# A change to a kernel

A Trainium2 kernel in raw Bass. Each change is traced through the code before it is run; then its result is given, and at the end why.

## The inputs

From the reference program:

~~~python
D_MODEL = 1024
BATCH = 1
SEQ = 512
DEPTH = 1
HEAD_DIM = 64
DSA_HEADS = 8
DSA_Q_RANK = 256
DSA_KV_RANK = 128
IDX_HEADS = 4
IDX_DIM = 64
DSA_TOPK_MAX = 256
MOBA_HEADS = 8
MOBA_BLOCK = 256
MOBA_TOPK = 3
D_FF = 2816
N_MOD = 9
DSA_Q_CHUNK = 128
MOBA_Q_CHUNK = 16
EPS = 1e-6
DSA_WIDTH = DSA_HEADS * HEAD_DIM
MOBA_WIDTH = MOBA_HEADS * HEAD_DIM
IN_SPLITS = (DSA_Q_RANK, DSA_KV_RANK, IDX_DIM, IDX_HEADS, MOBA_WIDTH, MOBA_WIDTH, MOBA_WIDTH, D_MODEL, D_MODEL)
IN_WIDTH = DSA_Q_RANK + DSA_KV_RANK + IDX_DIM + IDX_HEADS + 3 * MOBA_WIDTH + 2 * D_MODEL
kernel_name = "hybrid_dsa_moba_macaron_adaln"
_drawn_inputs = setup_inputs
def setup_inputs(seed: int = 0) -> dict:
    key = jax.random.key(seed)
    ks = jax.random.split(key, 32)
    def nrm(k, shape, scale):
        return jax.random.normal(k, shape, jnp.float32) * scale
    def gain(k, shape):
        return 1.0 + 0.02 * jax.random.normal(k, shape, jnp.float32)
    L = DEPTH
    return {
        "x": nrm(ks[0], (BATCH, SEQ, D_MODEL), 1.0),
        "c": nrm(ks[1], (BATCH, D_MODEL), 1.0),
        "w_ada": nrm(ks[2], (L, D_MODEL, N_MOD * D_MODEL), 0.1 * D_MODEL ** -0.5),
        "b_ada": nrm(ks[3], (L, N_MOD * D_MODEL), 0.01),
        "g_ffn1": gain(ks[4], (L, D_MODEL)),
        "w1_ffn1": nrm(ks[5], (L, D_MODEL, D_FF), D_MODEL ** -0.5),
        "w3_ffn1": nrm(ks[6], (L, D_MODEL, D_FF), D_MODEL ** -0.5),
        "w2_ffn1": nrm(ks[7], (L, D_FF, D_MODEL), D_FF ** -0.5),
        "g_mix": gain(ks[8], (L, D_MODEL)),
        "w_in": nrm(ks[9], (L, D_MODEL, IN_WIDTH), D_MODEL ** -0.5),
        "g_cq": gain(ks[10], (L, DSA_Q_RANK)),
        "g_ckv": gain(ks[11], (L, DSA_KV_RANK)),
        "g_kidx": gain(ks[12], (L, IDX_DIM)),
        "b_kidx": nrm(ks[13], (L, IDX_DIM), 0.01),
        "w_uq": nrm(ks[14], (L, DSA_Q_RANK, DSA_HEADS, HEAD_DIM), DSA_Q_RANK ** -0.5),
        "w_qidx": nrm(ks[15], (L, DSA_Q_RANK, IDX_HEADS, IDX_DIM), DSA_Q_RANK ** -0.5),
        "w_uk": nrm(ks[16], (L, DSA_KV_RANK, DSA_HEADS, HEAD_DIM), DSA_KV_RANK ** -0.5),
        "w_uv": nrm(ks[17], (L, DSA_KV_RANK, DSA_HEADS, HEAD_DIM), DSA_KV_RANK ** -0.5),
        "w_proj_dsa": nrm(ks[18], (L, DSA_WIDTH, D_MODEL), DSA_WIDTH ** -0.5),
        "w_proj_moba": nrm(ks[19], (L, MOBA_WIDTH, D_MODEL), MOBA_WIDTH ** -0.5),
        "w_out": nrm(ks[20], (L, D_MODEL, D_MODEL), D_MODEL ** -0.5),
        "g_ffn2": gain(ks[21], (L, D_MODEL)),
        "w1_ffn2": nrm(ks[22], (L, D_MODEL, D_FF), D_MODEL ** -0.5),
        "w3_ffn2": nrm(ks[23], (L, D_MODEL, D_FF), D_MODEL ** -0.5),
        "w2_ffn2": nrm(ks[24], (L, D_FF, D_MODEL), D_FF ** -0.5),
        "g_final": gain(ks[25], (D_MODEL,)),
    }
def setup_inputs(seed=0):
    import zlib
    import numpy as np
    out = dict(_drawn_inputs(seed))
    spreads = {}
    factors = {'g_ffn1': 2.668, 'g_ckv': 8.0, 'b_kidx': 2.989, 'g_ffn2': 7.078, 'g_final': 2.799}
    for name, (base, spread) in spreads.items():
        noise = np.random.default_rng([zlib.crc32(name.encode()), seed]).standard_normal(out[name].shape)
        drawn = base * np.exp(spread * noise) if base else spread * noise
        out[name] = __import__('jax').numpy.asarray(drawn.astype(out[name].dtype))
    for name, factor in factors.items():
        out[name] = (out[name] * factor).astype(out[name].dtype)
    return out
~~~

## The kernel

This version passes the check below. Parts that the changes do not touch are left out, as marked.

~~~python
from contextlib import ExitStack
import concourse.bass as bass
from concourse import mybir
F32 = mybir.dt.float32
F32R = mybir.dt.float32r
ALU = mybir.AluOpType
ACT = mybir.ActivationFunctionType
AX = mybir.AxisListType
P = 128
SEQ = 512
D_MODEL = 1024
D_FF = 2816
# ... lines 13 to 17 left out
KD = D_MODEL // P
KF = D_FF // P
KH = KF // 2
QT = SEQ // P
HP = HEADS // 2
N_MOD = 9
# ... lines 24 to 30 stand in the diff
U_MERGE = 92
U_OUT = 100
# ... lines 33 to 42 left out
def build_layer(nc, x_in, c_in, w_ada, b_ada, g_ffn1, w1_ffn1, w3_ffn1, w2_ffn1, g_mix, w_in, g_cq, g_ckv,
# ... lines 44 to 46 left out
    with ctx:
        base = -(-nc.sbuf_base // 64) * 64
        def at(name, shape, offset, dt=F32):
            return nc.alloc_sbuf_tensor_at(name, [P] + shape, dt, offset=base + offset)
# ... lines 51 to 54 left out
        xT = at("xT", [KD, SEQ], 45056)
        h_hi = at("h_hi", [KD, SEQ], 61440, F32R)
        h_lo = at("h_lo", [KD, SEQ], 77824, F32R)
        big = 94208
        g_hi = at("g_hi", [KF, SEQ], big, F32R)
        g_lo = at("g_lo", [KF, SEQ], big + 45056, F32R)
        y_hi = [None, h_hi, at("y2_hi", [KD, SEQ], big + 16384, F32R)]
        y_lo = [None, h_lo, at("y2_lo", [KD, SEQ], big + 61440, F32R)]
        tmp = at("tmp", [4, SEQ], big + 90112)
        nrm = at("nrm", [4, SEQ], big + 81920)
        ada = at("ada", [2, KD, 2 * P], big + 98304)
        part = [at(f"part{q}", [KD, P], big + 98304 + 8192 * q + 4096) for q in range(2)]
# ... lines 67 to 108 left out
        lat_r = at("lat_r", [2, SEQ], big + 108544)
        kn = at("kn", [QT, P], big + 112640)
# ... lines 111 to 116 stand in the diff
        cols = at("cols", [P], msc + 1024)
        rows = at("rows", [P], big + 81920)
# ... lines 119 to 121 left out
        mods = at("mods", [N_MOD * KD], msc + 2560)
        c_act = at("c_act", [KD], msc + 2880)
        a_mul = at("a_mul", [3, KD], msc + 2944)
# ... lines 125 to 139 left out
        ps = ctx.enter_context(nc.psum_tensor("ps", [P, 8, SEQ], F32))
        B_SUM, B_MOD, B_ADA, B_Y = 4, 5, 6, 6
        U0_BANK = (6, 7, 2, 3)
        FIN_BANK = (6, 7, 3, 2)
        def sem(name):
            return ctx.enter_context(nc.semaphore(name))
# ... lines 146 to 153 left out
        raw2_in = [sem(f"raw2_in{b}") for b in range(2)]
        hi_done = sem("hi_done")
        lo_done = sem("lo_done")
        unit_done = sem("unit_done")
        silu_done = sem("silu_done")
        g_done = sem("g_done")
        ghi_done = sem("ghi_done")
        glo_done = sem("glo_done")
        x_done = sem("x_done")
# ... lines 163 to 171 left out
        u_done = sem("u_done")
        hhi_done = sem("hhi_done")
        hlo_done = sem("hlo_done")
        ada0_in = [[sem(f"ada0_in{r}_{half}") for half in range(2)] for r in range(GROUPS)]
        ada_in = [sem(f"ada_in{b}") for b in range(2)]
# ... lines 177 to 250 left out
        sq_dve = sem("sq_dve")
        first_acc = sem("first_acc")
# ... lines 253 to 258 stand in the diff
        w_dn = [ktiles(w2_ffn1[0]), ktiles(w2_ffn2[0])]
        w_in_v, w_out_v = ktiles(w_in[0]), ktiles(w_out[0])
        w_pd_v, w_pm_v = ktiles(w_proj_dsa[0]), ktiles(w_proj_moba[0])
        w_ada_v = ktiles(w_ada[0])
        def nk_of(u):
            return KH if U_DOWN[0] <= u < U_LAT or u >= U_DOWN[1] else KD
        N_UNITS = U_DOWN[1] + 2 * KD
        def done(u):
            return u + 1 + SPL
        def split(u):
            return u + 1 + RAW
        def load_unit(sp, u, j, first, second, nk):
            sp.wait_ge(lo_done, split(U_LAT - (2 if j < 2 else 1)) if u < U_LAT + 4 else u + 1)
            dst = raw[j][:, 0:nk * P].rearrange("p (k n) -> p k n", k=nk)
# ... lines 273 to 278 left out
        def raw2_view(b, nk):
            return raw2[b][:, 0:nk * 2 * P].rearrange("p (k n) -> p k n", k=nk)
        def load_pair(sp, u, b, w, col, k0, nk):
            sp.wait_ge(lo_done, u - 2 + 1 + RAW)
            sp.dma_start(raw2_view(b, nk), w[:, k0:k0 + nk, bass.ds(col, 2 * P)]).then_inc(raw2_in[b], 16)
# ... lines 284 to 287 left out
        def tiles_of(w, nk):
            return w[:, 0:nk * P].rearrange("p (k n) -> p k n", k=nk)
        ROUNDS = U_LAT // 4
        ROUNDS_MIX = (U_UP[1] - U_LAT) // 4
        def split_hi(act, f, u4, j, nk):
# ... lines 293 to 299 stand in the diff
        def split_lo(dve, f, u4, j, nk):
            dve.wait_ge(hi_done, 4 * u4 + j + 1)
            nc.vector.tensor_tensor(tiles_of(w_lo[j % SPL], nk), raw_of(f, j, nk), tiles_of(w_hi[j % SPL], nk).bitcast(F32),
                                    ALU.subtract).then_inc(lo_done, 1)
        def ffn_of(u):
            return 0 if u < U_LAT else 1 if u >= U_UP[1] else None
        def hi_u(act, u):
            if u < N_UNITS:
                split_hi(act, ffn_of(u), u // 4, u % 4, nk_of(u))
        def lo_u(dve, u):
            if u < N_UNITS:
                split_lo(dve, ffn_of(u), u // 4, u % 4, nk_of(u))
        def mm3(bank, j, kk, rhs_hi, rhs_lo, start, stop):
            return passes(bank, w_hi[j % SPL][:, kk * P:(kk + 1) * P], w_lo[j % SPL][:, kk * P:(kk + 1) * P],
                          rhs_hi, rhs_lo, start, stop)
# ... lines 315 to 318 left out
        def unit(bank, j, rhs_hi, rhs_lo, nk=KD, k0=0, start=True, stop=True):
            for kk in range(nk):
                last = mm3(bank, j, kk, rhs_hi[:, k0 + kk, :], rhs_lo[:, k0 + kk, :],
                           start and kk == 0, stop and kk == nk - 1)
            return last
# ... lines 324 to 336 left out
        def pe_keep_busy(count, bank=B_MOD):
# ... lines 338 to 342 left out
        def dve_diag(dve, dst, r, done_sem, count):
            nc.vector.reciprocal(r, r).then_inc(rstd_done, 1)
            dve.wait_ge(rstd_done, count)
            nc.vector.tensor_tensor(dst.rearrange("p (t n) -> p t n", t=QT), ident[:, :].unsqueeze(1).broadcast_to([P, QT, P]),
                                    r.unsqueeze(2).broadcast_to([P, QT, P]), ALU.mult).then_inc(done_sem, 1)
        def act_y(act, n, k):
            nc.scalar.activation(y_hi[n][:, k, :], xT[:, k, :], ACT.Copy, scale=a_mul[:, n, k:k + 1]).then_inc(y_hi_done, 1)
        def dve_y(dve, n, k):
# ... lines 351 to 362 stand in the diff
            dve_diag(dve, tmp[:, 3, :], rtok[:, :], diag_done, n + 1 + (2 if n == 2 else 0))
# ... lines 364 to 378 left out
        def act_h(act, n, u):
            act.wait_ge(sum_done, n)
            nc.scalar.activation(rtok[:, :], ps[:, B_SUM, 0:QT], ACT.Sqrt, bias=eps[:, :], scale=1.0 / D_MODEL).then_inc(sqrt_done, 1)
            if n == 2:
                act_warm(act, ACT.Silu)
            for k in range(KD):
                act.wait_ge(u_done, KD * n + k + 1)
                if n == 1 and k < KD - 1:
# ... lines 387 to 393 stand in the diff
                if k == 3:
                    hi_u(act, u + 3)
            hi_u(act, u + 4)
        def load_rows(eng, vectors):
# ... lines 398 to 418 stand in the diff
                pe.wait_ge(ada_red, reduced)
            for r in range(2):
                last = nc.tensor.transpose(ps[:, B_ADA + b, r * P:(r + 1) * P], ada[:, b, 0, r * P:(r + 1) * P], ident[:, :])
            last.then_inc(ada_used, 1)
        def dve_ada_sums(dve, p, b):
            dve.wait_ge(ada_used, p + 1)
            nc.vector.tensor_reduce(mods[:, bass.ds(2 * p + ADA_FIRST, 2)],
                                    ps[:, B_ADA + b, 0:2 * P].rearrange("p (c n) -> p c n", c=2),
                                    AX.X, ALU.add).then_inc(ada_red, 1)
        def pe_first_pair(pe, u, ready, at_, bank=0):
# ... lines 429 to 488 left out
        def pe_ffn(pe, f):
            def up(i, j):
                pe.wait_ge(lo_done, U_UP[f] + 4 * i + j + 1 + RAW)
                if j % 2 == 0 and not (isinstance(i, int) and i == 1 and j == 0):
                    pe.wait_ge(g_done, KF * f + 2 * i + j // 2 + 1)
                unit(j, j, h_hi, h_lo).then_inc(unit_done, 1)
            if f == 0:
                for j in range(4):
                    pe.wait_ge(lo_done, U_UP[f] + 4 + j + 1 + RAW)
                    if j == 2:
                        pe.wait_ge(g_done, 4)
                    unit(j, j, h_hi, h_lo).then_inc(unit_done, 1)
                    if j == 0:
                        pe.wait_ge(g_done, 3)
                    if j % 2 == 0:
                        pe_ada(pe, j // 2, j // 2)
            else:
                pe_unscaled_pair(pe, 2, U_UP[f])
# ... lines 507 to 526 stand in the diff
                        pe_token_major(pe, 2 * i + j // 2 - 1, (j // 2 + 1) % 2)
            if f == 0:
                with pe.Fori(0, KD // 2) as i:
# ... lines 530 to 538 left out
        def pe_last_tile(pe):
            u, h = U_DOWN[1] + 2 * (KD - 1), SEQ // 2
            for part in range(2):
                pe.wait_ge(x_done, KD * 4 - 2 + part)
                for q in range(2):
                    if part == 0:
                        pe.wait_ge(lo_done, split(u + q))
                    for kk in range(KH):
                        k = KH * q + kk
                        hi = w_hi[(u + q) % SPL][:, kk * P:(kk + 1) * P]
                        lo = w_lo[(u + q) % SPL][:, kk * P:(kk + 1) * P]
                        dst = ps[:, 1 - part, 0:h]
# ... lines 551 to 566 left out
        def pe_last_sums(pe, part):
# ... lines 568 to 581 left out
                o = (2 * part + t) * P
                last = nc.tensor.transpose(ps[:, FIN_BANK[2 * part + t], 0:P], fin[:, (KD - 1) % 2, o:o + P], ident[:, :])
# ... lines 584 to 590 stand in the diff
        def act_pair(act, f, i, jp, nk):
            u = U_UP[f] + 4 * i + 2 * jp
            pair = KF * f + 2 * i + jp
            first = f == 0 and isinstance(i, int) and i == 0
            unscaled = f == 1 and isinstance(i, int) and i + jp == 0
            if unscaled:
                act.wait_ge(shift_done, 2)
                act.wait_ge(y_scaled, 3)
                nc.scalar.activation(tmp[:, 0, :], tmp[:, 0, :], ACT.Silu, bias=shift[:, 0:1]).then_inc(silu_done, 1)
            else:
                act.wait_ge(unit_done, u + 1 + SPL)
                act.wait_ge(g_done, pair + 1)
                nc.scalar.activation(tmp[:, jp, :], ps[:, U0_BANK[0] if first and jp == 0 else 2 * jp, :], ACT.Silu)\
                    .then_inc(silu_done, 1)
            if unscaled:
                hi_u(act, U_UP[1] + 5)
            elif f == 1 and isinstance(i, int) and i == 0:
                pass
            elif not first:
                if f == 0:
# ... lines 611 to 621 stand in the diff
            if not isinstance(p, int) or p >= 2:
                act.wait_ge(ada_used, p - 1)
            act.dma_start(ada[:, b], ada_cols(p)).then_inc(ada_in[b], 16)
        def act_ada_scaled(act, arrival, b):
            act.wait_ge(ada_in[b], arrival)
            for k in range(KD):
                last = nc.scalar.activation(ada[:, b, k, :], ada[:, b, k, :], ACT.Copy, scale=c_act[:, k:k + 1])
            last.then_inc(ada_mul, 1)
# ... lines 630 to 633 left out
        def dve_pair(dve, f, i, jp, nk):
            pair = KF * f + 2 * i + jp
            first = f == 0 and isinstance(i, int) and i == 0
            unscaled = f == 1 and isinstance(i, int) and i + jp == 0
            if unscaled:
                dve_unscale(dve, U_UP[1], (tmp[:, 0, :], tmp[:, 1, :]))
                lo_u(dve, U_UP[1] + 5)
                dve.wait_ge(y_scaled, 4)
                dve.wait_ge(silu_done, pair + 1)
                nc.vector.scalar_tensor_tensor(tmp[:, 2, :], tmp[:, 1, :], shift[:, 1:2], tmp[:, 0, :], ALU.add, ALU.mult)\
                    .then_inc(g_done, 1)
            else:
                if not first and not (f == 1 and isinstance(i, int) and i == 0):
                    for q in (2, 3):
                        split_lo(dve, f, U_UP[f] // 4 + i + (jp == 1), (2 * jp + q) % 4, nk)
                dve.wait_ge(silu_done, pair + 1)
# ... lines 650 to 660 stand in the diff
            with eng.Fori(1, KF // 2 - 1) as i:
                step(eng, f, i, 0, KD)
                step(eng, f, i, 1, KD)
            step(eng, f, KF // 2 - 1, 0, KD)
            step(eng, f, KF // 2 - 1, 1, KH)
# ... lines 666 to 683 left out
        def act_last_tile(act):
# ... lines 685 to 687 left out
            for part in range(2):
# ... lines 689 to 709 left out
                nc.scalar.activation(out_tok[:, t, 0:SEQ], out_tok[:, t, 0:SEQ], ACT.Copy, scale=rtok[:, t:t + 1]).then_inc(fin_act, 1)
                nc.scalar.activation(out_tok[:, t, SEQ:d * P], out_tok[:, t, SEQ:d * P], ACT.Copy, scale=rtok[:, t:t + 1])
                act.wait_ge(fin_psum, KD + part)
                nc.scalar.activation(out_tok[:, t, d * P:KD * P], ps[:, FIN_BANK[t], 0:P], ACT.Copy, scale=rtok[:, t:t + 1])\
                    .then_inc(fin_act, 1)
        def dve_last_tile(dve):
            d = KD - 1
# ... lines 717 to 722 stand in the diff
                dve.wait_ge(acc_done, 6 * 2 + d - 1)
                nc.vector.tensor_tensor(tmp[:, d % 2, t * P:(t + 1) * P], xT[:, d, t * P:(t + 1) * P], xT[:, d, t * P:(t + 1) * P],
                                        ALU.mult).then_inc(sq_dve, 1)
                if part == 0:
                    dve.wait_ge(sq_dve, 1)
                    dve.wait_ge(sq_done, KD * 3)
                    nc.vector.tensor_tensor(tmp[:, 2, half(0)], tmp[:, 2, half(0)], tmp[:, d % 2, half(0)], ALU.add).then_inc(first_acc, 1)
# ... lines 730 to 752 left out
        def dve_down(dve, f):
            if f == 0:
                dve_gate(dve)
            for d in range(KD):
                lo_u(dve, U_DOWN[f] + 2 * d + 2)
                dve_square_sum(dve, 1 + 2 * f, d - 1)
                if f == 0:
                    if d:
                        dve_y(dve, 1, d - 1)
                    dve_ada_sums(dve, KF - 2 + d, d % 2)
                    if d == KD - 1:
                        dve_mods(dve)
                if f and d == KD - 1:
# ... lines 766 to 771 stand in the diff
                dve_y(dve, 1, KD - 1)
        def dve_gate(dve):
            dve.wait_ge(ada_red, 2 + (48 - ADA_FIRST) // 2)
            nc.vector.tensor_tensor(mods[:, 16:48], mods[:, 16:48], cols[:, 16:48], ALU.add).then_inc(mod_done, 1)
            dve.wait_ge(mod_done, 1)
            nc.vector.tensor_scalar(o_mul[:, 0, :], mods[:, 16:24], 0.5, 0.5, ALU.mult, ALU.add).then_inc(mod_done, 1)
            nc.vector.tensor_scalar(o_mul[:, 1, :], mods[:, 40:48], 1.0, None, ALU.add).then_inc(mod_done, 1)
# ... lines 779 to 824 left out
        def prj_taken(pe, n):
            before = sum(by_act(i) == by_act(n) for i in range(n + 1))
# ... lines 827 to 829 left out
        block = ctx.enter_context(nc.Block())
# ... lines 831 to 880 left out
        def _(pe):
# ... lines 882 to 974 left out
            for n in range(14):
                bank = 4 + n % 3
# ... lines 977 to 1144 left out
        def _(act):
# ... lines 1146 to 1213 left out
            for q in range(16):
# ... lines 1215 to 1236 left out
                else:
                    hp = (q - 4) % HP
                    dst = (mq, mk, mvT)[(q - 4) // HP]
# ... lines 1240 to 1309 left out
            for q in range(KD):
# ... lines 1311 to 1314 left out
                nc.scalar.activation(h_hi[:, q, :], mrg[:, q % 2, 2, :], ACT.Copy).then_inc(yhi_done, 1)
            for q in range(KD):
                if q == KD - 1:
                    act_warm(act, ACT.Sqrt)
                hi_u(act, U_OUT + q + 2)
# ... lines 1320 to 1326 stand in the diff
            dve.sem_inc(lo_done, RAW + 4)
            dve.sem_inc(g_done, 2)
# ... lines 1329 to 1533 left out
            for q in range(KD):
# ... lines 1535 to 1543 left out
                nc.vector.tensor_tensor(h_lo[:, q, :], m[:, 2, :], h_hi[:, q, :].bitcast(F32), ALU.subtract).then_inc(ylo_done, 1)
            for q in range(KD):
# ... lines 1546 to 1548 left out
                dve.wait_ge(unit_done, done(U_OUT + q))
                residual(dve, 1, q, OUT_BANK[q % 4])
# ... lines 1551 to 1557 stand in the diff
            nc.gpsimd.memset(ident[:, :], 1.0).then_inc(const_step, 1)
            pool.wait_ge(const_step, 1)
# ... lines 1560 to 1595 left out
            for r, src in enumerate((cq[:, 0, :], cq[:, 1, :], ckv[:, :])):
                pool.wait_ge(evac, r + 1)
                nc.gpsimd.tensor_tensor(lat_sq[:, r, :], src, src, ALU.mult).then_inc(lsq_done, 1)
                if r == 1:
                    pool.wait_ge(lsq_done, 2)
                    nc.gpsimd.tensor_tensor(lat_sq[:, 0, :], lat_sq[:, 0, :], lat_sq[:, 1, :], ALU.add).then_inc(lsq_done, 1)
            pool.wait_ge(is_acc, 3 * IDX_HEADS)
            for c in range(1, QT):
                d = score[:, c - 1, c * P:(c + 1) * P]
                nc.gpsimd.affine_select(out=d, in_=d, compare_op=ALU.is_ge, fill=FUTURE, base=0, pattern=[[-1, P]],
# ... lines 1606 to 1611 stand in the diff
def kernel(**inputs):
    import numpy as _np
# ... lines 1614 to 1626 left out
~~~

## The check

Each version is built for the chip and then run in the instruction-level simulator with its race detector on. The run must end, and the outputs must be finite and agree with the reference within bounds. A version can fail by a data race, a semaphore race, a deadlock, NaN or inf, wrong values, a read of memory that it has not written, or a refusal by the build. The simulator fills memory that was never written with NaN and refuses most reads of bytes that still belong to an earlier tile.

## Change 1, to the kernel above

~~~diff
--- before.py
+++ after.py
@@ -24,7 +24,11 @@
 RAW = 4
 SPL = 2
 U_UP = [0, 108]
-U_DOWN = [44, 152]
+U_DOWN = [44, 116]
+SETS = 18
+QUADS = SETS // 2
+BL = KD // 2
+HS = SEQ // 2
 U_LAT = 60
 U_QKV = 64
 U_GATE = 76
@@ -111,6 +115,20 @@
         mrg = at("mrg", [2, 3, SEQ], big)
         out_tok = at("out_tok", [QT, D_MODEL], big + 98304)
         fin = at("fin", [2, SEQ], 61440)
+        def block(name, offset):
+            return at(name, [BL * P], offset, F32R)
+        blk_hi = {"a": block("a_hi", 22528), "s2": block("s2_hi", 24576), "d": block("d_hi", 26624), "b": block("b_hi", 28672),
+                  "s3": block("s3_hi", 30720), "s1": block("s1_hi", 45056), "s4": block("s4_hi", 49152)}
+        blk_lo = {"a": block("a_lo", 33792), "s2": block("s2_lo", 35840), "d": block("d_lo", 37888), "b": block("b_lo", 39936),
+                  "s3": block("s3_lo", 41984), "s1": block("s1_lo", 47104), "s4": block("s4_lo", 51200)}
+        u1_sb, x1_sb = at("u1_sb", [HS], 32768), at("x1_sb", [HS], 44032)
+        t1_hi, t1_lo = at("t1_hi", [BL, HS], 53248, F32R), at("t1_lo", [BL, HS], 57344, F32R)
+        t2_hi, t2_lo = at("t2_hi", [BL, HS], big + 98304, F32R), at("t2_lo", [BL, HS], big + 102400, F32R)
+        t3_hi, t3_lo = at("t3_hi", [BL, HS], big + 106496, F32R), at("t3_lo", [BL, HS], big + 110592, F32R)
+        u_a = at("u_a", [BL, SEQ], big + 32768)
+        t_raw = [at(f"t_raw{t}", [BL, HS], big + 16384 + 4096 * t) for t in range(4)]
+        raw_sum = [at(f"raw_sum{b}", [BL, P], b * 2 * 5632 + 8192) for b in range(2)]
+        x_spill = nc.dram_tensor("x_spill", [P, KD, SEQ], F32, kind="Internal").ap()
         msc = big + 114688
         ident = at("ident", [P], msc)
         ones = at("ones", [P], msc + 512)
@@ -253,6 +271,21 @@
         fin_act = sem("fin_act")
         fin_dve = sem("fin_dve")
         s_out = sem("s_out")
+        x_kept = sem("x_kept")
+        x_back = [sem(f"x_back{i}") for i in range(3)]
+        t_step = sem("t_step")
+        thi_done = sem("thi_done")
+        tlo_done = sem("tlo_done")
+        bsum_done = sem("bsum_done")
+        bhi_done = sem("bhi_done")
+        blo_done = sem("blo_done")
+        prod_done = sem("prod_done")
+        pre_done = sem("pre_done")
+        comb_done = sem("comb_done")
+        qsilu_done = sem("qsilu_done")
+        qg_done = sem("qg_done")
+        qghi_done = sem("qghi_done")
+        qglo_done = sem("qglo_done")
         def ktiles(w):
             return w.rearrange("(k p) n -> p k n", p=P)
         w_up = [[ktiles(w1_ffn1[0]), ktiles(w3_ffn1[0])], [ktiles(w1_ffn2[0]), ktiles(w3_ffn2[0])]]
@@ -293,7 +326,7 @@
             if f is None:
                 act.wait_ge(raw_in[j], 32 * (u4 - ROUNDS + 1))
             else:
-                act.wait_ge(raw2_in[j % 2], 16 * (u4 - (ROUNDS_MIX if f else 0)))
+                act.wait_ge(raw2_in[j % 2], 16 * (u4 - (ROUNDS_MIX if f else 0) + (QUADS if f and u4 >= U_DOWN[1] // 4 else 0)))
             if not isinstance(u4, int) or 4 * u4 + j >= 6:
                 act.wait_ge(unit_done, 4 * u4 + j + 1)
             nc.scalar.activation(tiles_of(w_hi[j % SPL], nk), raw_of(f, j, nk), ACT.Copy).then_inc(hi_done, 1)
@@ -351,12 +384,14 @@
             dve.wait_ge(y_hi_done, KD * (n - 1) + k + 1)
             nc.vector.scalar_tensor_tensor(y_lo[n][:, k, :], xT[:, k, :], a_mul[:, n, k:k + 1], y_hi[n][:, k, :].bitcast(F32),
                                            ALU.mult, ALU.subtract).then_inc(y_lo_done, 1)
+        def scaled_tile(n, k):
+            return u_a[:, k, :] if n == 2 and k < BL else nrm[:, k % 4, :]
         def dve_scaled(n, k):
-            nc.vector.scalar_tensor_tensor(nrm[:, k % 4, :], ps[:, B_SUM, :], a_mul[:, n, k:k + 1], xT[:, k, :],
+            nc.vector.scalar_tensor_tensor(scaled_tile(n, k), ps[:, B_SUM, :], a_mul[:, n, k:k + 1], xT[:, k, :],
                                            ALU.mult, ALU.mult).then_inc(u_done, 1)
         def dve_low(dve, n, k):
             dve.wait_ge(hhi_done, KD * n + k + 1)
-            nc.vector.scalar_tensor_tensor(h_lo[:, k, :], nrm[:, k % 4, :], mods[:, 24 * n + k:24 * n + k + 1],
+            nc.vector.scalar_tensor_tensor(h_lo[:, k, :], scaled_tile(n, k), mods[:, 24 * n + k:24 * n + k + 1],
                                            h_hi[:, k, :].bitcast(F32), ALU.add, ALU.subtract).then_inc(hlo_done, 1)
         def dve_h(dve, n, u):
             dve.wait_ge(sqrt_done, n + 1)
@@ -387,7 +422,7 @@
                     act.wait_ge(y_used, k + 1)
                 elif n == 1:
                     act.wait_ge(unit_done, done(u + 1))
-                nc.scalar.activation(h_hi[:, k, :], nrm[:, k % 4, :], ACT.Identity,
+                nc.scalar.activation(h_hi[:, k, :], scaled_tile(n, k), ACT.Identity,
                                      bias=mods[:, 24 * n + k:24 * n + k + 1]).then_inc(hhi_done, 1)
                 if k == 1:
                     hi_u(act, u + 2)
@@ -398,21 +433,346 @@
             for r, src in vectors:
                 v = src[0].rearrange("(r n) -> r n", n=P)
                 eng.dma_start(rows[r:r + v.shape[0], :], v).then_inc(s_rows, 16)
+        PLACE = {"a": 0, "s1": 1, "s2": 3, "d": 4, "b": 5, "s3": 6, "s4": 9}
+        LAST_PRODUCT = 7 * SETS
+        BANKS = ((0, 4, 5, 1), (2, 6, 7, 3))
+        def number(name, q, m):
+            if isinstance(q, int) and q == 0 and m == 0 and name in ("a", "s1"):
+                return 1 if name == "a" else 2
+            if isinstance(q, int) and q == QUADS - 1 and m == 1 and name == "s4":
+                return LAST_PRODUCT
+            return 14 * q + (7 * m + PLACE[name])
+        def first_set(q, m):
+            return isinstance(q, int) and q == 0 and m == 0
+        def second_set(q, m):
+            return isinstance(q, int) and q == 0 and m == 1
+        def last_set(q, m):
+            return isinstance(q, int) and q == QUADS - 1 and m == 1
+        def after(q, m):
+            return (q, 1) if m == 0 else (q + 1, 0)
+        def before(q, m):
+            return (q, 0) if m == 1 else (q - 1, 1)
+        def raw_block(name, m):
+            w = raw2_view(m, KD)
+            return {"a": w[:, 0:BL, 0:P], "b": w[:, BL:KD, 0:P], "c": w[:, 0:BL, P:2 * P], "d": w[:, BL:KD, P:2 * P],
+                    "s1": raw_sum[m][:, :, :], "s2": raw_sum[m][:, :, :], "s3": w[:, 0:BL, P:2 * P], "s4": raw_sum[m][:, :, :]}[name]
+        def tiles_of_block(w):
+            return w[:, :].rearrange("p (k n) -> p k n", k=BL)
+        SUMS = {"s1": 1, "s3": 2, "s2": 3, "s4": 4}
+        def block_hi(act, name, q, m):
+            n = number(name, q, m)
+            if name == "a":
+                act.wait_ge(raw2_in[m], 16 * (q + (U_UP[1] // 4 + 2 - ROUNDS_MIX)))
+            if name in SUMS:
+                act.wait_ge(bsum_done, 8 * q + (4 * m + SUMS[name]))
+            if first_set(q, m):
+                if name == "a":
+                    act.wait_ge(unit_done, done(U_UP[1] + 6))
+                if name == "d":
+                    act.wait_ge(unit_done, done(U_UP[1] + 7))
+            elif second_set(q, m) and name in ("a", "s1"):
+                act.wait_ge(prod_done, number(name, 0, 0))
+            elif not (first_set(q, m) and name == "s4"):
+                act.wait_ge(prod_done, n - 7)
+            nc.scalar.activation(tiles_of_block(blk_hi[name]), raw_block(name, m), ACT.Copy).then_inc(bhi_done, 1)
+        def block_lo(dve, name, q, m):
+            dve.wait_ge(bhi_done, number(name, q, m))
+            nc.vector.tensor_tensor(tiles_of_block(blk_lo[name]), raw_block(name, m), tiles_of_block(blk_hi[name]).bitcast(F32),
+                                    ALU.subtract).then_inc(blo_done, 1)
+        def pool_sums(pool, q, m):
+            pool.wait_ge(raw2_in[m], 16 * (q + (U_UP[1] // 4 + 2 - ROUNDS_MIX)))
+            if not (isinstance(q, int) and q == 0):
+                pool.wait_ge(blo_done, number("s4", q - 1, m))
+            x = raw_sum[m][:, :, :]
+            nc.gpsimd.tensor_tensor(x, raw_block("c", m), raw_block("d", m), ALU.add).then_inc(bsum_done, 1)
+            pool.wait_ge(bsum_done, 8 * q + (4 * m + 1))
+            nc.gpsimd.tensor_tensor(raw_block("c", m), raw_block("a", m), raw_block("c", m), ALU.subtract).then_inc(bsum_done, 1)
+            pool.wait_ge(blo_done, number("s1", q, m))
+            nc.gpsimd.tensor_tensor(x, x, raw_block("a", m), ALU.subtract).then_inc(bsum_done, 1)
+            pool.wait_ge(blo_done, number("s2", q, m))
+            nc.gpsimd.tensor_tensor(x, raw_block("b", m), x, ALU.subtract).then_inc(bsum_done, 1)
+        def pool_tokens(pool):
+            a1, a2 = u_a[:, :, 0:HS], u_a[:, :, HS:SEQ]
+            b1, b2 = nrm[:, :, 0:HS], nrm[:, :, HS:SEQ]
+            shift_a, shift_b = [mods[:, 48 + BL * i:48 + BL * (i + 1)].unsqueeze(2).broadcast_to([P, BL, HS]) for i in range(2)]
+            t1, t2, t3, t4 = [t[:, :, :] for t in t_raw]
+            pool.wait_ge(unit_done, done(U_UP[1] + 1))
+            pool.wait_ge(u_done, 2 * KD + BL)
+            nc.gpsimd.tensor_tensor(t1, a2, a1, ALU.subtract).then_inc(t_step, 1)
+            pool.wait_ge(u_done, 3 * KD)
+            nc.gpsimd.tensor_tensor(t4, b1, b2, ALU.subtract).then_inc(t_step, 1)
+            pool.wait_ge(hlo_done, 3 * KD)
+            nc.gpsimd.tensor_tensor(b2, b2, shift_b, ALU.add).then_inc(t_step, 1)
+            pool.wait_ge(t_step, 3)
+            nc.gpsimd.tensor_tensor(t2, b2, t1, ALU.subtract).then_inc(t_step, 1)
+            nc.gpsimd.tensor_tensor(a2, a2, shift_a, ALU.add).then_inc(t_step, 1)
+            pool.wait_ge(t_step, 5)
+            nc.gpsimd.tensor_tensor(t3, b2, a2, ALU.subtract).then_inc(t_step, 1)
+            nc.gpsimd.tensor_tensor(t4, t4, t1, ALU.add).then_inc(t_step, 1)
+        T4_AT = (slice(0, BL), slice(HS, SEQ))
+        def token_hi(act, t):
+            act.wait_ge(t_step, (1, 4, 6, 7)[t - 1])
+            if t == 1:
+                act.wait_ge(x_kept, 16)
+                act.wait_ge(u_done, 3 * KD)
+            if t == 4:
+                act.wait_ge(unit_done, done(U_UP[1] + 7))
+            dst = (t1_hi[:, :, :], t2_hi[:, :, :], t3_hi[:, :, :], h_hi[:, T4_AT[0], T4_AT[1]])[t - 1]
+            nc.scalar.activation(dst, t_raw[t - 1][:, :, :], ACT.Copy).then_inc(thi_done, 1)
+        def token_lo(dve, t):
+            dve.wait_ge(thi_done, t)
+            hi = (t1_hi[:, :, :], t2_hi[:, :, :], t3_hi[:, :, :], h_hi[:, T4_AT[0], T4_AT[1]])[t - 1]
+            lo = (t1_lo[:, :, :], t2_lo[:, :, :], t3_lo[:, :, :], h_lo[:, T4_AT[0], T4_AT[1]])[t - 1]
+            nc.vector.tensor_tensor(lo, t_raw[t - 1][:, :, :], hi.bitcast(F32), ALU.subtract).then_inc(tlo_done, 1)
+        def tokens_of(name):
+            if name == "a":
+                return h_hi[:, 0:BL, 0:HS], h_lo[:, 0:BL, 0:HS]
+            if name == "b":
+                return h_hi[:, BL:KD, 0:HS], h_lo[:, BL:KD, 0:HS]
+            if name == "s4":
+                return h_hi[:, BL:KD, HS:SEQ], h_lo[:, BL:KD, HS:SEQ]
+            if name == "d":
+                return h_hi[:, T4_AT[0], T4_AT[1]], h_lo[:, T4_AT[0], T4_AT[1]]
+            return {"s1": (t1_hi, t1_lo), "s2": (t2_hi, t2_lo), "s3": (t3_hi, t3_lo)}[name]
+        def product(pe, name, q, m, bank, fresh):
+            pe.wait_ge(blo_done, number(name, q, m))
+            t_hi, t_lo = tokens_of(name)
+            dst = ps[:, bank, 0:HS]
+            for kk in range(BL):
+                hi, lo = [w[name][:, kk * P:(kk + 1) * P] for w in (blk_hi, blk_lo)]
+                nc.tensor.matmul(dst, hi, t_hi[:, kk, :], start=fresh and kk == 0, stop=False, skip_group_check=not fresh)
+                nc.tensor.matmul(dst, hi, t_lo[:, kk, :], start=False, stop=False, skip_group_check=not fresh)
+                last = nc.tensor.matmul(dst, lo, t_hi[:, kk, :], start=False, stop=kk == BL - 1, skip_group_check=not fresh)
+            last.then_inc(prod_done, 1)
+        def late_product(pe, q, m):
+            pe.wait_ge(comb_done, 8 * q + (4 * m + 3))
+            product(pe, "s4", q, m, BANKS[m][2], False)
+        def pe_set(pe, q, m):
+            c11, p4, p5, u1 = BANKS[m]
+            if isinstance(q, int) and q == 0:
+                pe.wait_ge(g_done, KF + 5 + m)
+            else:
+                pe.wait_ge(pre_done, 4 * q + (2 * m - 2))
+                pe.wait_ge(comb_done, 8 * q + (4 * m - 4))
+            product(pe, "a", q, m, c11, True)
+            if first_set(q, m):
+                pe.wait_ge(tlo_done, 1)
+            product(pe, "s1", q, m, p5, True)
+            if not first_set(q, m):
+                late_product(pe, *before(q, m))
+            if first_set(q, m):
+                pe.wait_ge(tlo_done, 2)
+            product(pe, "s2", q, m, u1, True)
+            if first_set(q, m):
+                pe.wait_ge(tlo_done, 4)
+            product(pe, "d", q, m, p4, True)
+            pe.wait_ge(pre_done, 4 * q + (2 * m + 1))
+            product(pe, "b", q, m, c11, False)
+            pe.wait_ge(comb_done, 8 * q + (4 * m + 1))
+            product(pe, "s3", q, m, u1, False)
+        def act_first_product(act, q, m):
+            act.wait_ge(prod_done, number("a", q, m))
+            if not first_set(q, m):
+                act.wait_ge(comb_done, 8 * q + (4 * m - 1))
+            nc.scalar.activation(x1_sb[:, :], ps[:, BANKS[m][0], 0:HS], ACT.Copy).then_inc(pre_done, 1)
+        def act_corner(act, q, m):
+            act.wait_ge(prod_done, number("b", q, m))
+            if m == 0:
+                if not first_set(q, m):
+                    act.wait_ge(qg_done, q)
+                nc.scalar.activation(tmp[:, 0, 0:HS], ps[:, BANKS[m][0], 0:HS], ACT.Silu).then_inc(pre_done, 1)
+            else:
+                if isinstance(q, int) and q == 0:
+                    act.wait_ge(glo_done, KF + 4)
+                else:
+                    act.wait_ge(qglo_done, q)
+                nc.scalar.activation(tmp[:, 2, 0:HS], ps[:, BANKS[m][0], 0:HS], ACT.Copy).then_inc(pre_done, 1)
+        def act_silu(act, q):
+            act.wait_ge(comb_done, 8 * q + 4)
+            w = tmp[:, 0:2, :].rearrange("p f n -> p (f n)")[:, HS:2 * SEQ]
+            nc.scalar.activation(w, w, ACT.Silu).then_inc(qsilu_done, 1)
+        def act_ghi(act, q):
+            act.wait_ge(qg_done, q + 1)
+            nc.scalar.activation(g_hi[:, bass.ds(2 * q + 4, 2), :], tmp[:, 2:4, :], ACT.Copy).then_inc(qghi_done, 1)
+        def dve_middle(dve, q, m):
+            dve.wait_ge(prod_done, number("s2", q, m))
+            if not first_set(q, m):
+                dve.wait_ge(comb_done, 8 * q + 4 * m)
+            dve.wait_ge(pre_done, 4 * q + (2 * m + 1))
+            nc.vector.tensor_tensor(u1_sb[:, :], ps[:, BANKS[m][3], 0:HS], x1_sb[:, :], ALU.add).then_inc(comb_done, 1)
+        def dve_lower(dve, q, m):
+            dve.wait_ge(prod_done, number("s3", q, m))
+            dve.wait_ge(comb_done, 8 * q + (4 * m + 1))
+            if m == 1:
+                if isinstance(q, int) and q == 0:
+                    dve.wait_ge(glo_done, KF + 4)
+                else:
+                    dve.wait_ge(qglo_done, q)
+            elif not first_set(q, m):
+                dve.wait_ge(qg_done, q)
+            c11, p4, p5, u1 = BANKS[m]
+            nc.vector.tensor_tensor(x1_sb[:, :], ps[:, u1, 0:HS], x1_sb[:, :], ALU.add).then_inc(comb_done, 1)
+            dve.wait_ge(comb_done, 8 * q + (4 * m + 2))
+            nc.vector.tensor_tensor(tmp[:, 1 + 2 * m, :].rearrange("p (h n) -> p h n", h=2), ps[:, p4:p5 + 1, 0:HS],
+                                    x1_sb[:, :].unsqueeze(1).broadcast_to([P, 2, HS]), ALU.add).then_inc(comb_done, 1)
+        def dve_upper(dve, q, m):
+            dve.wait_ge(prod_done, number("s4", q, m))
+            nc.vector.tensor_tensor(tmp[:, 2 * m, HS:SEQ], ps[:, BANKS[m][2], 0:HS], u1_sb[:, :], ALU.add).then_inc(comb_done, 1)
+        def dve_g(dve, q):
+            dve.wait_ge(comb_done, 8 * q + 8)
+            dve.wait_ge(pre_done, 4 * q + 4)
+            dve.wait_ge(qsilu_done, q + 1)
+            nc.vector.tensor_tensor(tmp[:, 2:4, :], tmp[:, 0:2, :], tmp[:, 2:4, :], ALU.mult).then_inc(qg_done, 1)
+        def dve_glo(dve, q):
+            dve.wait_ge(qghi_done, q + 1)
+            dst = bass.ds(2 * q + 4, 2)
+            nc.vector.tensor_tensor(g_lo[:, dst, :], tmp[:, 2:4, :], g_hi[:, dst, :].bitcast(F32), ALU.subtract).then_inc(qglo_done, 1)
+        def act_set(act, q, m):
+            nq, nm = after(q, m)
+            if not first_set(q, m):
+                block_hi(act, "s3", q, m)
+                act_first_product(act, q, m)
+            if not last_set(q, m):
+                block_hi(act, "a", nq, nm)
+                block_hi(act, "s1", nq, nm)
+            block_hi(act, "s4", q, m)
+            if not last_set(q, m):
+                block_hi(act, "s2", nq, nm)
+            if m == 1:
+                act_silu(act, q)
+            if not last_set(q, m):
+                block_hi(act, "d", nq, nm)
+                block_hi(act, "b", nq, nm)
+            act_corner(act, q, m)
+            if m == 0 and not first_set(q, m):
+                act_ghi(act, q - 1)
+        def dve_set(dve, q, m):
+            nq, nm = after(q, m)
+            if not first_set(q, m):
+                dve_lower(dve, *before(q, m))
+                block_lo(dve, "s3", q, m)
+            if not last_set(q, m):
+                block_lo(dve, "a", nq, nm)
+                block_lo(dve, "s1", nq, nm)
+            if not first_set(q, m):
+                dve_upper(dve, *before(q, m))
+            block_lo(dve, "s4", q, m)
+            if not first_set(q, m):
+                dve_middle(dve, q, m)
+                if m == 0:
+                    dve_g(dve, q - 1)
+            if not last_set(q, m):
+                block_lo(dve, "s2", nq, nm)
+                block_lo(dve, "d", nq, nm)
+            if m == 1 and not second_set(q, m):
+                dve_glo(dve, q - 1)
+            if not last_set(q, m):
+                block_lo(dve, "b", nq, nm)
+        def sets(eng, step):
+            for m in range(2):
+                step(eng, 0, m)
+            with eng.Fori(1, QUADS - 1) as q:
+                for m in range(2):
+                    step(eng, q, m)
+            for m in range(2):
+                step(eng, QUADS - 1, m)
+        def act_up2(act):
+            act_pair(act, 1, 0, 0, KD)
+            act_pair(act, 1, 0, 1, KD)
+            token_hi(act, 1)
+            act_pair(act, 1, 1, 0, KD)
+            token_hi(act, 2)
+            token_hi(act, 3)
+            act_pair_silu(act, 1, 1)
+            for name in ("a", "s1", "s2", "d"):
+                block_hi(act, name, 0, 0)
+            act_first_product(act, 0, 0)
+            token_hi(act, 4)
+            block_hi(act, "b", 0, 0)
+            block_hi(act, "s3", 0, 0)
+            act_pair_ghi(act, 1, 1)
+            sets(act, act_set)
+            act.wait_ge(prod_done, number("d", QUADS - 1, 1))
+            hi_u(act, U_DOWN[1])
+            act_ghi(act, QUADS - 1)
+            act.wait_ge(prod_done, LAST_PRODUCT)
+            act.wait_ge(comb_done, 4 * SETS)
+            hi_u(act, U_DOWN[1] + 1)
+        def dve_up2(dve):
+            dve_pair(dve, 1, 0, 0, KD)
+            dve_pair(dve, 1, 0, 1, KD)
+            token_lo(dve, 1)
+            dve_pair(dve, 1, 1, 0, KD)
+            token_lo(dve, 2)
+            token_lo(dve, 3)
+            for name in ("a", "s1", "s2"):
+                block_lo(dve, name, 0, 0)
+            dve_pair_g(dve, 1, 1)
+            block_lo(dve, "d", 0, 0)
+            token_lo(dve, 4)
+            block_lo(dve, "b", 0, 0)
+            dve_middle(dve, 0, 0)
+            block_lo(dve, "s3", 0, 0)
+            dve_pair_glo(dve, 1, 1)
+            sets(dve, dve_set)
+            lo_u(dve, U_DOWN[1])
+            dve_lower(dve, QUADS - 1, 1)
+            dve_upper(dve, QUADS - 1, 1)
+            dve_g(dve, QUADS - 1)
+            dve_glo(dve, QUADS - 1)
+            lo_u(dve, U_DOWN[1] + 1)
+        def pool_up2(pool):
+            for m in range(2):
+                pool_sums(pool, 0, m)
+            with pool.Fori(1, QUADS) as q:
+                for m in range(2):
+                    pool_sums(pool, q, m)
         def sp_ffn(sp, f):
             if f == 1:
                 for b in range(2):
                     load_pair(sp, U_UP[f] + b, b, w_up[f][b], 0, 0, KD)
                 sp.wait_ge(part_raw, 4)
-            else:
                 for b in range(2):
                     load_pair(sp, U_UP[f] + 4 + b, b, w_up[f][b], 2 * P, 0, KD)
-                sp.dma_start(ada[:, 0], ada_cols(0)).then_inc(ada_in[0], 16)
-            with sp.Fori(1 if f else 2, KF // 2) as i:
+                sp.wait_ge(x_done, 3 * KD)
+                sp.dma_start(x_spill, xT[:, :, :]).then_inc(x_kept, 16)
+                sp_sets(sp)
+                return
+            for b in range(2):
+                load_pair(sp, U_UP[f] + 4 + b, b, w_up[f][b], 2 * P, 0, KD)
+            sp.dma_start(ada[:, 0], ada_cols(0)).then_inc(ada_in[0], 16)
+            with sp.Fori(2, KF // 2) as i:
                 for b in range(2):
                     load_pair(sp, U_UP[f] + 4 * i + b, b, w_up[f][b], i * (2 * P), 0, KD)
             with sp.Fori(0, KD // 2) as i:
                 for b in range(2):
                     load_pair(sp, U_DOWN[f] + 4 * i + b, b, w_dn[f], i * (2 * P), b * KH, KH)
+        def load_set(sp, q, m):
+            if isinstance(q, int) and q == 0:
+                sp.wait_ge(lo_done, split(U_UP[1] + 6 + m))
+            else:
+                sp.wait_ge(blo_done, number("s3", q - 1, m))
+                sp.wait_ge(bsum_done, 4 * (2 * (q - 1) + m) + 4)
+            sp.dma_start(raw2_view(m, KD), w_up[1][m][:, :, bass.ds(2 * P * q + 4 * P, 2 * P)]).then_inc(raw2_in[m], 16)
+        def sp_sets(sp):
+            for m in range(2):
+                load_set(sp, 0, m)
+            with sp.Fori(1, QUADS) as q:
+                for m in range(2):
+                    load_set(sp, q, m)
+            def x_again(part, tiles, product):
+                sp.wait_ge(prod_done, product)
+                sp.dma_start(xT[:, tiles, :], x_spill[:, tiles, :]).then_inc(x_back[part], 16)
+            sp.wait_ge(blo_done, number("s4", QUADS - 1, 0))
+            load_pair(sp, U_DOWN[1], 0, w_dn[1], 0, 0, KH)
+            x_again(0, slice(0, 2), number("s1", QUADS - 1, 1))
+            sp.wait_ge(blo_done, LAST_PRODUCT)
+            load_pair(sp, U_DOWN[1] + 1, 1, w_dn[1], 0, KH, KH)
+            x_again(1, slice(BL, KD), number("s1", QUADS - 1, 1))
+            x_again(2, slice(2, BL), LAST_PRODUCT)
+            with sp.Fori(1, KD // 2) as i:
+                for b in range(2):
+                    load_pair(sp, U_DOWN[1] + 4 * i + b, b, w_dn[1], i * (2 * P), b * KH, KH)
         def pe_ada(pe, p, b, reduced=None):
             pe.wait_ge(ada_sum, p + 1)
             if reduced is not None:
@@ -507,20 +867,41 @@
                 pe_second_pair(pe, 2, U_UP[f] + 2)
                 for j in range(4):
                     up(1, j)
-            with pe.Fori(2, KF // 2) as i:
-                for j in range(4):
-                    up(i, j)
-                    if f == 0 and j % 2 == 0:
-                        pe_ada(pe, 2 * i + j // 2 - 2, j // 2, 2 * i + j // 2 - 1)
+                for m in range(2):
+                    pe_set(pe, 0, m)
+                with pe.Fori(1, QUADS) as q:
+                    for m in range(2):
+                        pe_set(pe, q, m)
+            if f == 0:
+                with pe.Fori(2, KF // 2) as i:
+                    for j in range(4):
+                        up(i, j)
+                        if j % 2 == 0:
+                            pe_ada(pe, 2 * i + j // 2 - 2, j // 2, 2 * i + j // 2 - 1)
             def down(i, tiles, units=4):
                 for j in range(units):
                     pe.wait_ge(lo_done, U_DOWN[f] + 4 * i + j + 1 + RAW)
                     if j % 2 == 0:
-                        pe.wait_ge(g_done, KF * (f + 1) + 1)
+                        if f == 0:
+                            pe.wait_ge(g_done, KF + 1)
+                        else:
+                            pe.wait_ge(pre_done, 2 * (SETS - 1))
+                            pe.wait_ge(comb_done, 4 * (SETS - 1))
                         pe.wait_ge(x_done, KD * (1 + 2 * f) + 2 * i + j // 2 - 1)
-                    pe.wait_ge(glo_done, KF * f + KH * (j % 2 + 1))
-                    unit(j // 2, j, g_hi, g_lo, nk=KH, k0=KH * (j % 2), start=j % 2 == 0, stop=j % 2 == 1)\
-                        .then_inc(unit_done, 1)
+                    if f == 0:
+                        pe.wait_ge(glo_done, KH * (j % 2 + 1))
+                    else:
+                        pe.wait_ge(glo_done, KF + 4)
+                        pe.wait_ge(qglo_done, QUADS if j % 2 else 4)
+                    if f == 1 and isinstance(i, int) and i + j == 0:
+                        unit(0, 0, g_hi, g_lo, nk=4, stop=False)
+                        late_product(pe, QUADS - 1, 1)
+                        for kk in range(4, KH):
+                            last = mm3(0, 0, kk, g_hi[:, kk, :], g_lo[:, kk, :], False, False)
+                        last.then_inc(unit_done, 1)
+                    else:
+                        unit(j // 2, j, g_hi, g_lo, nk=KH, k0=KH * (j % 2), start=j % 2 == 0, stop=j % 2 == 1)\
+                            .then_inc(unit_done, 1)
                     if f == 0 and j % 2 == 0:
                         pe_ada(pe, KF - 2 + 2 * i + j // 2, j // 2, KF - 1 + 2 * i + j // 2)
                     if j in tiles:
@@ -584,7 +965,7 @@
             last.then_inc(fin_psum, 1)
         def pe_token_major(pe, d, slot):
             pe.wait_ge(fin_done, d + 1)
-            pe.wait_ge(g_done, 2 * KF + 2)
+            pe.wait_ge(qg_done, QUADS)
             for t in range(QT):
                 last = nc.tensor.transpose(ps[:, 2 + slot, t * P:(t + 1) * P], fin[:, slot, t * P:(t + 1) * P], ident[:, :])
             last.then_inc(fin_psum, 1)
@@ -611,11 +992,19 @@
                     act_ada(act, 2 * i + jp, jp)
                 split_hi(act, f, U_UP[f] // 4 + i + (jp == 1), (2 * jp + 2) % 4, nk)
                 split_hi(act, f, U_UP[f] // 4 + i + (jp == 1), (2 * jp + 3) % 4, nk)
+            act_pair_high(act, pair, i, jp)
+            if f == 0 and not (first and jp == 0):
+                act_ada_scaled(act, 16 * i + 16, jp)
+        def act_pair_high(act, pair, i, jp):
             act.wait_ge(g_done, pair + 1 + 2)
             nc.scalar.activation(g_hi[:, bass.ds(2 * i + jp, 1), :], tmp[:, 2 + jp:3 + jp, :],
                                  ACT.Copy).then_inc(ghi_done, 1)
-            if f == 0 and not (first and jp == 0):
-                act_ada_scaled(act, 16 * i + 16, jp)
+        def act_pair_silu(act, i, jp):
+            act.wait_ge(unit_done, done(U_UP[1] + 4 * i + 2 * jp))
+            act.wait_ge(g_done, KF + 2 * i + jp + 1)
+            nc.scalar.activation(tmp[:, jp, :], ps[:, 2 * jp, :], ACT.Silu).then_inc(silu_done, 1)
+        def act_pair_ghi(act, i, jp):
+            act_pair_high(act, KF + 2 * i + jp, i, jp)
         def ada_cols(p):
             return w_ada_v[:, :, bass.ds(p * 2 * P + ADA_FIRST * P, 2 * P)]
         def act_ada(act, p, b):
@@ -650,11 +1039,19 @@
                 dve.wait_ge(unit_done, U_UP[f] + 4 * i + 2 * jp + 2 + SPL)
                 nc.vector.tensor_tensor(tmp[:, 2 + jp, :], tmp[:, jp, :], ps[:, U0_BANK[1] if first and jp == 0 else 2 * jp + 1, :],
                                         ALU.mult).then_inc(g_done, 1)
+            dve_pair_low(dve, pair, i, jp)
+            if f == 0 and not (isinstance(i, int) and i == 0):
+                dve_ada_sums(dve, 2 * i + jp - 2, jp)
+        def dve_pair_low(dve, pair, i, jp):
             dve.wait_ge(ghi_done, pair + 1)
             nc.vector.tensor_tensor(g_lo[:, bass.ds(2 * i + jp, 1), :], tmp[:, 2 + jp:3 + jp, :],
                                     g_hi[:, bass.ds(2 * i + jp, 1), :].bitcast(F32), ALU.subtract).then_inc(glo_done, 1)
-            if f == 0 and not (isinstance(i, int) and i == 0):
-                dve_ada_sums(dve, 2 * i + jp - 2, jp)
+        def dve_pair_g(dve, i, jp):
+            dve.wait_ge(silu_done, KF + 2 * i + jp + 1)
+            dve.wait_ge(unit_done, done(U_UP[1] + 4 * i + 2 * jp + 1))
+            nc.vector.tensor_tensor(tmp[:, 2 + jp, :], tmp[:, jp, :], ps[:, 2 * jp + 1, :], ALU.mult).then_inc(g_done, 1)
+        def dve_pair_glo(dve, i, jp):
+            dve_pair_low(dve, KF + 2 * i + jp, i, jp)
         def pairs(eng, f, step):
             step(eng, f, 0, 0, KD)
             step(eng, f, 0, 1, KD)
@@ -717,6 +1114,7 @@
             for part in range(2):
                 t = 2 * part + 1
                 dve.wait_ge(unit_done, done(U_DOWN[1] + 2 * d + part))
+                dve.wait_ge(x_back[1], 16)
                 nc.vector.scalar_tensor_tensor(xT[:, d, half(part)], ps[:, 1 - part, 0:SEQ // 2], o_mul[:, 2, d:d + 1],
                                                xT[:, d, half(part)], ALU.mult, ALU.add).then_inc(x_done, 1)
                 dve.wait_ge(x_done, KD * 3 + d + 1 + part)
@@ -766,6 +1164,8 @@
                     dve_last_tile(dve)
                     return
                 dve.wait_ge(unit_done, done(U_DOWN[f] + 2 * d + 1))
+                if f:
+                    dve.wait_ge(x_back[1 if d >= BL else d // 2 * 2], 16)
                 residual(dve, 2 * f, d, d % 2)
                 lo_u(dve, U_DOWN[f] + 2 * d + 3)
             if f == 0:
@@ -1320,7 +1720,7 @@
                 act_square(act, 2, q)
                 act_y(act, 2, q)
             act_h(act, 2, U_UP[1])
-            pairs(act, 1, act_pair)
+            act_up2(act)
             act_down(act, 1)
         @block.vector
         def _(dve):
@@ -1551,7 +1951,7 @@
                 lo_u(dve, U_OUT + q + 2)
             dve_y(dve, 2, KD - 1)
             dve_h(dve, 2, U_UP[1])
-            pairs(dve, 1, dve_pair)
+            dve_up2(dve)
             dve_down(dve, 1)
         @block.gpsimd
         def _(pool):
@@ -1606,6 +2006,8 @@
                                         channel_multiplier=1).then_inc(causal_done, 1)
             pool.wait_ge(x_done, 2 * KD + 1)
             shift_parts(2, [raw_of(1, q, KD) for q in range(2)])
+            pool_tokens(pool)
+            pool_up2(pool)
 _INS = ["x", "c", "w_ada", "b_ada", "g_ffn1", "w1_ffn1", "w3_ffn1", "w2_ffn1", "g_mix", "w_in", "g_cq", "g_ckv",
         "g_kidx", "b_kidx", "w_uq", "w_qidx", "w_uk", "w_uv", "w_proj_dsa", "w_proj_moba", "w_out", "g_ffn2",
         "w1_ffn2", "w3_ffn2", "w2_ffn2", "g_final"]
~~~

### Trace

1. Hunks in order.
 - U_DOWN[1] moves 152→116; SETS=18, QUADS=9.
 - New SBUF views: blk_hi/blk_lo over w_hi, w_lo and xT; u1_sb, x1_sb, t1..t3, u_a, t_raw, raw_sum; DRAM x_spill.
 - Fifteen new semaphore names (x_back has three).
 - split_hi: the raw2_in count gets +QUADS in the second down phase.
 - scaled_tile keeps tiles 0..3 of n=2 in u_a.
 - The large block: seven products per set in BANKS (0,4,5,1) and (2,6,7,3), with Pool sums, ACT hi, DVE lo and DVE combines.
 - SP: spill, set loads, reload of xT.
 - pe_ffn, pe_token_major: new waits, and a late product inside the first down unit.
 - act_pair and dve_pair are cut into parts; x_back waits are added; act_up2, dve_up2 and pool_up2 are called.

2. Is the algebra right? Blocks a, b, c, d are A11, A12, A21, A22. Pool makes s1=c+d, s3=a-c, s2=s1-a, s4=b-s2. Tokens: t1=B12-B11, t2=B22-t1, t3=B22-B12, and t4=(b1-b2)+t1=B21-t2, the negative of the usual T4, so its product is added. dve_lower forms P1+P6+P7, then adds banks p4 and p5. dve_upper adds U2=u1_sb to P5+P3. The corner is a plus b in one bank. All four outputs match the seven-product scheme.

3. Do the token steps order themselves? `b2 += shift` waits hlo_done 24, after ACT and DVE read nrm. a2's update waits t_step 3. t4 overwrites h_hi[:, 0:4, 256:512] after `unit_done, done(U_UP[1] + 7)`, the last full-width unit. These are ordered.

4. Placement bytes. a_hi 22528, s2_hi 24576, d_hi 26624, b_hi 28672, s3_hi 30720, u1_sb 32768..33792; the lo side mirrors this from 33792, with x1_sb 44032..45056. s1, s4 and t1 fill 45056..61440, which is xT. ACT waits `x_kept, 16` and u_done 24 in token_hi(1), before block_hi s1. raw_sum at 8192..10240 lies past the 8192 bytes that a KD pair fills in an 11264-byte slot. No overlap is left open here.

5. raw2_in counts: f=0 rounds 1..14 use 14 loads; rounds 27 and 28 are loads 15 and 16; set q waits 16*(q+17), so 272 for q=0 and 400 for q=8. Down round 29 waits 16*(29-12+9)=416, the 26th load. The counts agree.

6. Product numbers in PE order. Set 0: a1 s1 2 s2 3 d4 b5 s3 6. Set 1: a7 s1 8 s4(0,0) 9 s2 10 d11 b12 s3 13. Set 2: a14 s1 15 s4(0,1) 16. Last set (8,1): a119 s1 120 s4(8,0) 121 s2 122 d123 b124 s3 125, then s4(8,1) 126 in the down phase. number() gives these, with 126 by its exception (the formula would give 112+7+9=128). ACT and DVE issue the blocks in the same order, so bhi_done and blo_done agree.

7. PSUM. For set s, PE waits pre_done 2(s-1) and comb_done 4(s-1), so set s-2, the previous user of the same four banks, is wholly read. b waits for pre_done 2s+1 (x1_sb copied), s3 for comb 4s+1, late s4 for comb 4s+3. Set 0 waits g_done KF+5=27, which is 2+22+3, so pair (1,0) has left banks 0 and 1; set 1 waits 28, which frees banks 2 and 3. Accumulation without start lands on the same columns whose bits the fresh product set. Holds.

8. Reuse of weight blocks on ACT: `act.wait_ge(prod_done, n - 7)`. The rule needs the same name one set earlier to have number n-7. Middle trip, s4(1,0): n=14+9=23, n-7=16=s4(0,1), right. s4(8,0): n=121, n-7=114; s4(7,1)=98+7+9=114, right. First trips: a(0,1)=7 and s1(0,1)=8 have their own branch, waiting 1 and 2. s4(0,1): 16-7=9, right.

9. Last trip, s4(8,1): number is 126, so the wait is prod_done ≥ 119. The earlier reader of blk_hi["s4"] is product s4(8,0), number 121. The wait is two short: 119 is met when a(8,1) ends, with s1(8,1) and then s4(8,0) still to come.

10. Does another wait close it? Before this block, act_set(8,1) runs block_hi s3 (prod ≥118), then act_first_product: prod ≥119 and comb_done ≥ 64+4-1=67. PE's late_product(8,0) waits comb_done 8*8+3=67 too, so 67 only permits that read and does not follow it. block_hi s4 also waits bsum_done 72. Pool reaches that after blo_done ≥122 (s2(8,1)), which DVE does in dve_set(8,0). dve_upper(8,0), the DVE wait on prod 121, comes only in dve_set(8,1). No edge from product 121 reaches ACT. last_set skips the next set's a and s1 blocks, and act_silu stands after s4.

11. Is it a real overlap? After comb 67 ACT does one [128,256] copy and then writes 512 elements per partition into s4_hi (49152..51200). PE after the same point has 12 matmuls of s4(8,0) reading those bytes as weights, perhaps behind part of s1. Engines are ordered only by semaphores, as the Trainium skill's architecture page says, so the write may fall before or within the reads. s4_lo is safe: DVE writes it after dve_upper(8,0) has waited 121.

12. Deadlock? act_corner(q,1) waits qglo_done q; DVE gives it in dve_set(q,1) after act_ghi(q-1) in act_set(q,0). At the end, PE's late s4(8,1) sits in unit 116 after four k tiles; it needs lo_done 121, given by lo_u(116) before dve_lower(8,1), and comb 71. hi_u(117) waits prod 126 and comb 72. No cycle appears.

13. Reload: x tiles 0,1 (s1) after 120, tiles 4..7 (t1) after 120, tiles 2,3 (s4) after 126; residual waits on the matching x_back. Ordered. hi_u(116) covers 22528..28160 after prod 123; hi_u(117) covers u1_sb after comb 72. Both closed.

14. Weighing: algebra, counts, banks and progress hold. One fault remains: the renumbered last s4 makes `n - 7` 119 where 121 is needed, leaving ACT's write of s4_hi unordered with PE's read for s4(8,0). Wrong values might follow, but the race detector should meet the unordered pair first. The forecast is a data race in SBUF.

Verdict before the run: it fails with a data race (chance of passing: 5 in 100).

### Result

The version failed with a data race.

~~~text
RaceCondition: Single-core race (core 0)
WRITE(s4_hi_177) without proper synchronization with prior op READ(s4_hi_177) which is PE instruction #5104, but this WRITE is only synchronized with PE instructions through #5090.
Prior Instruction I-3900 :  PE Matmult out=[dt.float32@ps_set+2560:[[4096, 128], [1, 256]]] in=[dt.float32r@h_lo_61_set+2304:[[4096, 128], [1, 256]], dt.float32r@s4_hi_177_set:[[512, 128], [1, 128]]] start_tensor_calc=False stop_tensor_calc=False tile_size=(128, 128) tile_position=(0, 0) 
Current Instruction I-5922 : ACT Activation wait:S[prod_done]>=119 out=[dt.float32r@s4_hi_177_set:[[512, 128], [1, 512]]] in=[dt.float32@raw_sum1_199_set:[[512, 128], [1, 512]], 0, 1, 0] func=ActivationFunctionType.Copy  update:S[bhi_done]++1
~~~

## Trying a fix

Steps 9 to 11 found this fault. The ACT write from `raw_sum1` waiting 119 is s4(8,1), renumbered 126; PE #5090 ends a(8,1). PE #5104, bank 5 against `h_lo`, reads `s4_hi` for s4(8,0), number 121. `block_hi` must wait for 121; numbering stays.

~~~diff
--- before.py
+++ after.py
@@ -473,4 +473,6 @@
             elif second_set(q, m) and name in ("a", "s1"):
                 act.wait_ge(prod_done, number(name, 0, 0))
+            elif last_set(q, m) and name == "s4":
+                act.wait_ge(prod_done, number(name, q, 0))
             elif not (first_set(q, m) and name == "s4"):
                 act.wait_ge(prod_done, n - 7)
~~~

The new branch waits for product 121, the last reader of `s4_hi` before the write. No cycle arises: late_product(8,0) needs comb_done 67 and blo_done 121, and neither depends on the s4(8,1) block. The other names keep distance 7, and `dve_upper` already guards the low half. The remaining risk is a second fault in the down phase or the reload of `xT`, hidden until now; the trace's counts there agree, so a pass is likely. Chance of passing: 88 in 100.

The patched version passed the check.

The run confirms that waiting for product 121 before s4(8,1) is copied closes the race, and that no second fault appears in the check; the patched version was not run on a chip. It cures the fault. It gives up the overlap of that one copy with s4(8,0). No other wait in `block_hi` meets this renumbered product, and all seven products stay. `a` and `s1` of set (0,0) are numbered out of step too: they stand 6, not 7, before the same names in set (0,1), and the `second_set` branch already waits for them.

## Why change 1 failed

A buffer may be overwritten once its last reader is known to have finished. The rule is the Trainium skill's architecture page: engines run in parallel, and semaphores order them. A chip could load overwritten weights and spoil one block of g; not run. The kernel before the change has neither `s4_hi` nor these product numbers.

The trace in hindsight. The forecast was right, by the real cause. Steps 8 and 9 decided it, and step 10 ruled out the other waits. Step 11 is false in "12 matmuls of s4(8,0) reading those bytes": per k tile two of the three matmuls take `hi`, so 8 read s4_hi and 4 read s4_lo. Step 4 places the raw pairs, and step 13 the down units' weights, through left-out lines; the patched version, differing from the failing one by this wait alone, settles those overlaps, the counts and the absence of deadlock for the simulator.

To carry over. When buffer-reuse waits are written as "own number minus a stride" and an item is numbered out of that stride, at either end or between, recompute its own wait and the wait of the item that next takes its buffer against the actual number of the buffer's last reader. Where the wait falls short, look for another ordered path from that reader to the write.
